# A change to a kernel

A Trainium2 kernel in raw Bass. Each change is traced through the code before it is run; then its result is given, and at the end why.

## The inputs

From the reference program:

~~~python
D_MODEL = 1024
BATCH = 1
SEQ = 256
DEPTH = 2
D_A = 512
CONV_WIDTH = 3
H_B = 4
DK_B = 128
DV_B = 128
D_BK = H_B * DK_B
D_BV = H_B * DV_B
HGRN_CHUNK = 16
G_C = 4
GC_CH = 128
D_C = G_C * GC_CH
SGU_CHUNK = 128
D_FF = 2816
N_EXPERTS = 8
TOP_K = 2
D_FF_EXPERT = 2816
N_DENSE = (DEPTH + 1) // 2
N_MOE = DEPTH // 2
N_IN = 3 * D_A + 2 * D_BK + 2 * D_BV + 2 * D_C + 3 * D_MODEL
EPS = 1e-6
LB_FLOOR = 1e-30
kernel_name = "hybrid_conv_hgrn2_gmlp_moe_adaln"
_drawn_inputs = setup_inputs
def setup_inputs(seed: int = 0) -> dict:
    key = jax.random.key(seed)
    ks = jax.random.split(key, 32)
    f32 = jnp.float32
    def nrm(k, shape, scale):
        return jax.random.normal(k, shape, f32) * scale
    return {
        "x": nrm(ks[0], (BATCH, SEQ, D_MODEL), 1.0),
        "c": nrm(ks[1], (BATCH, D_MODEL), 1.0),
        "ada_w": nrm(ks[2], (DEPTH, D_MODEL, 6 * D_MODEL), D_MODEL ** -0.5),
        "ada_b": nrm(ks[3], (DEPTH, 6 * D_MODEL), 0.02),
        "norm_mix_w": 1.0 + nrm(ks[4], (DEPTH, D_MODEL), 0.02),
        "norm_ffn_w": 1.0 + nrm(ks[5], (DEPTH, D_MODEL), 0.02),
        "w_in": nrm(ks[6], (DEPTH, D_MODEL, N_IN), D_MODEL ** -0.5),
        "conv_w": nrm(ks[7], (DEPTH, CONV_WIDTH, D_A), CONV_WIDTH ** -0.5),
        "hgrn_lb_logits": nrm(ks[8], (DEPTH, D_BK), 0.5),
        "hgrn_norm_w": 1.0 + nrm(ks[9], (DEPTH, D_BV), 0.02),
        "sgu_norm_w": 1.0 + nrm(ks[10], (DEPTH, D_C), 0.02),
        "sgu_w": nrm(ks[11], (DEPTH, G_C, SGU_CHUNK, SGU_CHUNK), SGU_CHUNK ** -0.5),
        "sgu_b": 1.0 + nrm(ks[12], (DEPTH, G_C, SGU_CHUNK), 0.1),
        "w_br_a": nrm(ks[13], (DEPTH, D_A, D_MODEL), D_A ** -0.5),
        "w_br_b": nrm(ks[14], (DEPTH, D_BV, D_MODEL), D_BV ** -0.5),
        "w_br_c": nrm(ks[15], (DEPTH, D_C, D_MODEL), D_C ** -0.5),
        "w_o": nrm(ks[16], (DEPTH, D_MODEL, D_MODEL), D_MODEL ** -0.5),
        "ffn_w1": nrm(ks[17], (N_DENSE, D_MODEL, D_FF), D_MODEL ** -0.5),
        "ffn_w3": nrm(ks[18], (N_DENSE, D_MODEL, D_FF), D_MODEL ** -0.5),
        "ffn_w2": nrm(ks[19], (N_DENSE, D_FF, D_MODEL), D_FF ** -0.5),
        "moe_router_w": nrm(ks[20], (N_MOE, D_MODEL, N_EXPERTS), D_MODEL ** -0.5),
        "moe_router_b": nrm(ks[21], (N_MOE, N_EXPERTS), 0.01),
        "moe_w1": nrm(ks[22], (N_MOE, N_EXPERTS, D_MODEL, D_FF_EXPERT), D_MODEL ** -0.5),
        "moe_w3": nrm(ks[23], (N_MOE, N_EXPERTS, D_MODEL, D_FF_EXPERT), D_MODEL ** -0.5),
        "moe_w2": nrm(ks[24], (N_MOE, N_EXPERTS, D_FF_EXPERT, D_MODEL), D_FF_EXPERT ** -0.5),
        "final_norm_w": 1.0 + nrm(ks[25], (D_MODEL,), 0.02),
    }
def setup_inputs(seed=0):
    import zlib
    import numpy as np
    out = dict(_drawn_inputs(seed))
    spreads = {}
    factors = {'hgrn_lb_logits': 3.821,
     'hgrn_norm_w': 14.009,
     'sgu_norm_w': 17.71,
     'moe_router_b': 33.455,
     'final_norm_w': 7.944,
     'norm_ffn_w': 3.29}
    for name, (base, spread) in spreads.items():
        noise = np.random.default_rng([zlib.crc32(name.encode()), seed]).standard_normal(out[name].shape)
        drawn = base * np.exp(spread * noise) if base else spread * noise
        out[name] = __import__('jax').numpy.asarray(drawn.astype(out[name].dtype))
    for name, factor in factors.items():
        out[name] = (out[name] * factor).astype(out[name].dtype)
    return out
~~~

## The kernel

This version passes the check below. Parts that the changes do not touch are left out, as marked.

~~~python
from contextlib import ExitStack
import concourse.bass as bass
from concourse import mybir
P = 128
F32 = mybir.dt.float32
F32R = mybir.dt.float32r
I32 = mybir.dt.int32
U32 = mybir.dt.uint32
U8 = mybir.dt.uint8
ALU = mybir.AluOpType
ACT = mybir.ActivationFunctionType
AX_X = mybir.AxisListType.X
T = 256
TT = T // P
D = 1024
KD = D // P
HB = 4
FF = 2816
NF = FF // P
NE = 8
DEPTH = 2
EPS = 1e-6
LB_FLOOR = 1e-30
NLEV = 9
CAP = 104
# ... lines 26 to 31 stand in the diff
HEAD_GROUPS = ["f", "q", "ab", "ac", "ah", "i", "v", "u", "g"]
BRANCHES = ["a", "c", "b"]
ADA_B, C_ROW, LB_ROW, NA_ROWS = 0, 96, 104, 112
NMIX, NFFN, CONV, HNW, SNW, NB_ROWS = 0, 16, 32, 56, 64, 72
PIECE = 1024
GROUPS = [list(range(4 * g, min(4 * g + 4, NF))) for g in range(-(-NF // 4))]
HID_PIECES = [8 if len(g) == 4 else 4 for g in GROUPS]
HID = sum(HID_PIECES)
NPC = HID + NF
RAW = 11
SPL = 6
AHEAD = SPL - 1
# ... lines 44 to 52 left out
assert sum(FFN_TAKE) == KD * len(FFN_ADA)
FFN_SUMS = {next(p for p in range(NF // 2) if sum(FFN_TAKE[:p + 1]) >= KD * (n + 1)) + 1: s
            for n, s in enumerate(FFN_ADA)}
# ... lines 56 to 61 stand in the diff
def unit_plan():
    plan = [(("x", j), "A") for j in range(4)] + [(("vec", 0), "A")]
    for l in range(DEPTH):
# ... lines 65 to 68 left out
        for b in BRANCHES:
            plan += [((l, "gate" + b, j), "A") for j in range(4)]
            plan += [((l, "y" + b, j), "D") for j in range(4)]
        plan += [((l, "wo", j), "D") for j in range(4)]
        if l == 0:
# ... lines 74 to 80 stand in the diff
    for l in range(DEPTH):
        plan += [((l, "norm1"), "A")]
        if l == 0:
            plan += [(("ada", 1), "D"), (("ada", 0), "D")]
# ... lines 85 to 94 left out
UNITS = unit_plan()
EVENTS = event_plan()
UNIT_AT = {k: n for n, (k, _) in enumerate(UNITS)}
EVENT_AT = {k: n for n, (k, _) in enumerate(EVENTS)}
def unit_signals():
    used = direct = 0
    signal = {}
    for key, _ in UNITS:
        kind = key[1] if len(key) == 3 and isinstance(key, tuple) else key[0]
        if kind in ("i", "v", "ffn"):
            used += 4 if key[-1] % 2 == 0 else 0
            signal[key] = ("used", used, used)
        elif kind in HEAD_GROUPS or kind in ("gatea", "gateb", "gatec", "wo", "ya", "yb", "yc"):
            used += 1 if kind[0] == "y" else 2
            signal[key] = ("used", used, used)
        else:
            direct += 1
# ... lines 112 to 118 stand in the diff
    def section():
        s = next(sections)
        return [(("ada", k), "ada_w", s // 6, k * P, (s % 6) * D, PIECE) for k in range(KD)]
    for k, (zero, one) in enumerate(zip(section(), section())):
        use = ("mod", k // 2) if k % 2 else ("ada1", k)
        out += [zero, (use,) + one[1:]]
    for l in range(DEPTH):
# ... lines 126 to 135 left out
        for b in BRANCHES:
            gates = [("split", "w_in", l, q * 512, GATE0[b] + 256 * j, 256) for j in range(4) for q in range(2)]
# ... lines 138 to 176 left out
def emptied(plan, upto, who):
    return sum(1 for _, w in plan[:upto + 1] if w == who)
def program(nc, x, c, ada_w, ada_b, norm_mix_w, norm_ffn_w, w_in, conv_w, lb_logits, hgrn_norm_w,
# ... lines 180 to 182 left out
    with ExitStack() as ctx:
        def sb(name, shape, dt=F32):
            return ctx.enter_context(nc.sbuf_tensor(name, shape, dt))
        def sem(name):
            return ctx.enter_context(nc.semaphore(name))
        psU = [ctx.enter_context(nc.psum_tensor(f"psU{i}", [P, 512], F32)) for i in range(4)]
        psA = [ctx.enter_context(nc.psum_tensor(f"psA{i}", [P, 512], F32)) for i in range(4)]
        T_BANKS = [psA[2 * (EVENT_AT["gather0"] % 2) + j] for j in range(2)]
        Y_BANKS = [psA[2 * ((EVENT_AT["gather0"] + 1) % 2) + j] for j in range(2)]
# ... lines 192 to 194 left out
        with ExitStack() as dense:
            hS = dense.enter_context(nc.sbuf_tensor("hS", [P, 2, KD, T], F32R))
            merged = dense.enter_context(nc.sbuf_tensor("merged", [P, KD, T], F32))
# ... lines 198 to 203 left out
        work = sb("work", [P, 10, 1024])
# ... lines 205 to 213 left out
        ident = sb("ident", [P, P])
        ones = sb("ones", [P, P])
        tri = sb("tri", [P, P])
        rstd = sb("rstd", [P, T])
        vst = sb("vst", [P, 8])
        early = sb("early", [P, 4])
        eps = sb("eps", [P, 1])
        small = sb("small", [P, 16])
        iotas = sb("iotas", [P, 2, P], I32)
        rtw = sb("rtw", [P, KD, NE])
        rtb = sb("rtb", [P, NE])
# ... lines 225 to 233 stand in the diff
        FB, KB, QB, GB, QT, KT, ITOK, AB, AC, AH = (work[:, j, :] for j in range(10))
        VTOK, UB, GS, YB, OSQ, OSD = AB, AC, KB, FB, KT, QT
        hidden0 = work[:, 0:6, :].rearrange("p a b -> p (a b)")[:, 0:NF * T].rearrange("p (f t) -> p f t", t=T)
        xrow = sig[:, :, :].rearrange("p a b -> p (a b)").rearrange("p (t d) -> p t d", t=TT)
        stackA = merged[:, 0, 0:P]
        stackB = merged[:, 1, 0:P]
        wrow = AC.rearrange("p (l g s) -> p l g s", l=DEPTH, g=HB)
        htok = work[:, 0:2, :]
# ... lines 242 to 253 stand in the diff
        s_fw = sem("finalw_loaded")
        s_out = sem("out_stored")
# ... lines 256 to 262 left out
        s_unit = sem("unit_ready")
        s_uA = sem("act_unit_emptied")
        s_uD = sem("dve_unit_emptied")
        s_ev = sem("event_ready")
        s_eA = sem("act_event_emptied")
# ... lines 268 to 276 left out
        s_v = sem("dve_step")
# ... lines 278 to 284 left out
        s_yl = sem("branch_input_low")
        s_mh = sem("merged_high")
# ... lines 287 to 313 stand in the diff
            (stackA[ADA_B:ADA_B + 96, :], ada_b.rearrange("l (r p) -> (l r) p", p=P)),
            (stackA[C_ROW:C_ROW + KD, :], c.rearrange("b (r p) -> (b r) p", p=P)),
# ... lines 316 to 330 left out
        def _(sp):
# ... lines 332 to 351 left out
            for pos, (_, name, l, row, col, cols) in enumerate(PIECES):
# ... lines 353 to 355 left out
                src = tensors[name][l, row:row + k * P, col:col + cols].rearrange("(k p) n -> p k n", p=P)
                sp.dma_start(raw[:, pos % RAW, :].rearrange("p (k n) -> p k n", k=k), src) \
                    .then_inc(s_raw[pos % RAW], 16)
            def item_sources(e):
                w1, w3 = (w[0, bass.ds(e, 1)].rearrange("a d f -> (a d) f") for w in (moe_w1, moe_w3))
                w2 = moe_w2[0, bass.ds(e, 1)].rearrange("a f d -> (a f) d")
                src = []
# ... lines 363 to 368 left out
            def load_piece(n, k, src):
                slot = (RAW0 + n) % RAW
                sp.dma_start(raw[:, slot, :].rearrange("p (k n) -> p k n", k=k), src).then_inc(s_raw[slot], 16)
            def first_pieces(i, e):
                for n, (k, src) in enumerate(item_sources(e)[:RAW]):
                    sp.lower_ap(src)
                    who, count = low_part(NPC - RAW + n)
                    sp.wait_ge(s_lo[who], (i - 1) * LOWS[who] + (LOW0[who] + count))
                    load_piece(n, k, src)
            def other_pieces(i, e):
                for n, (k, src) in list(enumerate(item_sources(e)))[RAW:]:
                    sp.lower_ap(src)
                    who, count = low_part(n - RAW)
                    sp.wait_ge(s_lo[who], i * LOWS[who] + (LOW0[who] + count))
                    load_piece(n, k, src)
# ... lines 384 to 389 stand in the diff
            other_pieces(NE - 1, NE - 1)
            sp.wait_ge(s_items, 1)
            n_items = sp.value_load(nitem[0:1, 0:1], min_val=NE, max_val=MAXI)
# ... lines 393 to 397 left out
            for tt in range(TT):
                sp.wait_ge(s_fin, tt + 1)
                sp.dma_start(out[0, tt * P:(tt + 1) * P, :], oacc[:, tt, :]).then_inc(s_out, 16)
            sp.wait_ge(s_out, 16 * TT)
        @block.gpsimd
        def _(pool):
            step = 0
            def link(ins):
                nonlocal step
                step += 1
                ins.then_inc(s_pool, 1)
                pool.wait_ge(s_pool, step)
# ... lines 410 to 427 left out
            def low(n):
                pool.wait_ge(s_hi, n + 1)
                pool.tensor_tensor(split[:, n % SPL, 1, :], raw[:, SPLIT_POS[n] % RAW, :],
                                   split[:, n % SPL, 0, :].bitcast(F32), ALU.subtract).then_inc(s_lo["G"], 1)
            for n in range(NSPLIT):
                if n == (NSPLIT + 2 * NF) // 2:
                    pool.wait_ge(s_ev, EVENT_AT[(0, "o")] + 1)
                    pool.memset(sc[:, :, :, :], 0.0).then_inc(s_sc, 1)
                if LOW[n][0] == "G":
                    low(n)
            pool.wait_ge(s_unit, SIGNAL["mod", 10][1])
# ... lines 439 to 445 stand in the diff
            def open_unit(key):
                n = units[0]
                assert UNITS[n][0] == key, (key, UNITS[n])
                if n >= 4:
                    who = UNITS[n - 4][1]
                    pe.wait_ge(s_uA if who == "A" else s_uD, emptied(UNITS, n - 4, who))
                units[0] += 1
                return psU[n % 4]
            def open_event(key):
                n = events[0]
                assert EVENTS[n][0] == key, (key, EVENTS[n])
                if n >= 2:
                    who = EVENTS[n - 2][1]
                    pe.wait_ge(s_eA if who == "A" else s_eD, emptied(EVENTS, n - 2, who))
                events[0] += 1
                return psA[2 * (n % 2)], psA[2 * (n % 2) + 1]
            def mm(o, a, b, start, stop):
                return pe.matmul(o, a, b, start=start, stop=stop, skip_group_check=True)
# ... lines 464 to 493 left out
            def project_rows(key):
                banks = [open_unit(key(tt)) for tt in range(TT)]
# ... lines 496 to 634 left out
            def dense_ffn():
                for pair in range(NF // 2):
                    banks = [open_unit(("ffn", 2 * pair + m)) for m in range(2)]
# ... lines 638 to 650 left out
                for key in ("down0", "down1"):
                    banks = open_event(key)
# ... lines 653 to 691 left out
            for j in range(4):
# ... lines 693 to 697 left out
                last.then_inc(s_unit, 1)
            pe.wait_ge(s_small, 16 * len(stacks))
            bank = open_unit(("vec", 0))
            pe.transpose(bank[:, 0:NA_ROWS], stackA[0:NA_ROWS, :], ident[0:NA_ROWS, 0:NA_ROWS])
            pe.transpose(bank[:, NA_ROWS:NA_ROWS + NB_ROWS], stackB[0:NB_ROWS, :],
                         ident[0:NB_ROWS, 0:NB_ROWS]).then_inc(s_unit, 1)
# ... lines 704 to 714 stand in the diff
                    if tt == 0:
                        pe.wait_ge(s_hh, 3 * KD // 2 + k // 2 + 1)
                    last = mm(bank[:, tt * NE:(tt + 1) * NE], merged[:, k, tt * P:(tt + 1) * P], rtw[:, k, :],
                              k == 0, k == KD - 1)
            last.then_inc(s_unit, 1)
# ... lines 720 to 725 left out
            mm(bank[:, 2 * NE:3 * NE], ones[:, :], route[:, 0, NE:2 * NE], False, True).then_inc(s_unit, 1)
            for key, src in (("htok", merged), ("xtok", xT)):
                for j in range(4):
                    bank = open_unit((key, j))
                    tt, half = j // 2, j % 2
# ... lines 731 to 733 left out
                    last.then_inc(s_unit, 1)
            pe.wait_ge(s_gw, 1)
            for j in range(2):
# ... lines 737 to 739 left out
                last.then_inc(s_unit, 1)
            def gather(banks):
                for m in range(KD):
                    for tt in range(TT):
# ... lines 744 to 760 stand in the diff
            pe.wait_ge(s_items, 1)
            n_items = pe.value_load(nitem[0:1, 0:1], min_val=NE, max_val=MAXI)
            with pe.Fori(0, n_items) as i:
                def piece(n, stationary, outs):
# ... lines 765 to 770 left out
                    last.then_inc(s_used, 1)
                def turn(g):
                    pe.wait_ge(s_hrow, i * len(GROUPS) + (g + 1))
                    if g >= 2:
                        pe.wait_ge(s_hlo, i * len(GROUPS) + (g - 1))
                    for m in range(len(GROUPS[g])):
                        last = pe.transpose(T_BANKS[g % 2][:, m * CAP:(m + 1) * CAP],
                                            sig[0:CAP, 2 + g % 2, m * P:(m + 1) * P], ident[0:CAP, 0:CAP])
                    last.then_inc(s_turn, 1)
                n = 0
                for g, tiles in enumerate(GROUPS):
# ... lines 782 to 790 stand in the diff
                        per = PIECE // width
                        for q in range(KD // per):
                            piece(n, lambda xs, k: xE[:, xs, k, :],
                                  [(o, q * per + kk, slice(kk * width, (kk + 1) * width),
                                    q == 0 and kk == 0, q == KD // per - 1 and kk == per - 1) for kk in range(per)])
                            n += 1
# ... lines 797 to 823 stand in the diff
        def _(act):
            step = [0]
            def link(ins):
                step[0] += 1
                ins.then_inc(s_a, 1)
                act.wait_ge(s_a, step[0])
            split_now = [0]
            def high_parts(upto):
                for n in range(split_now[0], min(upto, NSPLIT)):
                    pos = SPLIT_POS[n]
                    act.wait_ge(s_raw[pos % RAW], 16 * (pos // RAW + 1))
                    if n >= SPL:
                        act.wait_ge(s_used, n - SPL + 1)
                    copy(split[:, n % SPL, 0, :], raw[:, pos % RAW, :]).then_inc(s_hi, 1)
                split_now[0] = max(split_now[0], min(upto, NSPLIT))
            def unit(key):
                kind, count, used = SIGNAL[key]
                upto = used + AHEAD
                if "gate" in str(key):
                    upto = min(upto, SIGNAL[key[0], key[1], 3][2] + 4)
                elif key[0] == "ffn":
                    upto = min(used + 4, SIGNAL["ffn", NF - 1][2])
                if used:
                    high_parts(upto)
                act.wait_ge(s_used if kind == "used" else s_unit, count)
                return psU[UNIT_AT[key] % 4]
# ... lines 850 to 853 left out
            def copy(o, i):
                return act.activation(o, i, ACT.Copy)
# ... lines 856 to 866 left out
            def norm(l, second):
# ... lines 868 to 884 left out
                for k in range(KD):
# ... lines 886 to 889 left out
                    ins = act.activation(dst, merged[:, k, :], ACT.Identity, bias=mod[:, l, sh:sh + 1])
                    if k % 2:
                        ins.then_inc(s_hh, 1)
            def half(buf, j):
                return buf[:, j * 512:(j + 1) * 512]
            def mixer(l):
# ... lines 896 to 899 left out
                for g in HEAD_GROUPS:
                    for j in range(2):
# ... lines 902 to 916 left out
                        if (g, j) == ("g", 0):
                            banks = event((l, "ostat"))
                            std(half(OSD, 0), banks[0][:, :], P)
                            std(half(OSD, 1), banks[1][:, :], P).then_inc(s_eA, 1)
                        if (g, j) == ("u", 0):
                            banks = event((l, "o"))
                            act.activation(half(OSQ, 0), banks[0][:, :], ACT.Square)
                            act.activation(half(OSQ, 1), banks[1][:, :], ACT.Square).then_inc(s_osq, 1)
                for n, b in enumerate(BRANCHES):
                    for j in range(4):
# ... lines 927 to 934 left out
                        if j == 0:
                            act.wait_ge(s_y, 3 * l + {"a": 1, "c": 2, "b": 3}[b])
                            src = {"a": AH, "c": UB, "b": YB}[b]
# ... lines 938 to 945 left out
            for f in range(NF):
                bank = unit(("ffn", f))
                act.activation(sig[:, f % 4, 0:T], bank[:, 0:T], ACT.Sigmoid).then_inc(s_sig, 1)
            mixer(1)
            def item_high(i, n):
                pos = RAW0 + n
                act.wait_ge(s_raw[pos % RAW], i * (16 * NPC // RAW) + 16 * (pos // RAW + 1))
                act.wait_ge(s_used, i * NPC + (USED0 + n - SPL + 1))
                copy(split[:, (NSPLIT + n) % SPL, 0, :], raw[:, pos % RAW, :]).then_inc(s_hi, 1)
# ... lines 955 to 962 stand in the diff
            for j in range(2):
                copy(g2bc[:, j * 512:(j + 1) * 512], unit(("g2", j))[:, :]).then_inc(s_uA, 1)
            def tokens(banks):
                for j in range(2):
                    last = copy(xE[:, 0, 4 * j:4 * j + 4, :].rearrange("p a b -> p (a b)"), banks[j][:, 0:4 * CAP])
                last.then_inc(s_xhi, 1)
            tokens(event("gather0"))
# ... lines 970 to 980 stand in the diff
                    copy(hidE[:, 0, tiles[0]:tiles[-1] + 1, :].rearrange("p a b -> p (a b)"),
                         T_BANKS[g % 2][:, 0:len(tiles) * CAP]).then_inc(s_hhi, 1)
                for n in range(NPC):
                    if n >= first:
# ... lines 985 to 992 stand in the diff
                        tokens(psU[0:2])
# ... lines 994 to 1001 stand in the diff
                std(vst[:, 2 + tt:3 + tt], vst[:, tt:tt + 1], D).then_inc(s_vst, 1)
        @block.vector
        def _(dve):
            step = [0]
            def link(ins):
                step[0] += 1
                ins.then_inc(s_v, 1)
            def settle():
                dve.wait_ge(s_v, step[0])
# ... lines 1011 to 1018 left out
            def unit(key):
                kind, count, used = SIGNAL[key]
                upto = used + AHEAD - 1
                if key[0] in ("ffn", "mod"):
                    upto = min(upto, SIGNAL["ffn", NF - 1][2])
                if used:
                    low_parts(upto)
                dve.wait_ge(s_used if kind == "used" else s_unit, count)
                return psU[UNIT_AT[key] % 4]
            def unit_done(key):
                dve.wait_ge(s_uD, emptied(UNITS, UNIT_AT[key], "D"))
            def event(key):
                n = EVENT_AT[key]
                dve.wait_ge(s_ev, n + 1)
                return psA[2 * (n % 2)], psA[2 * (n % 2) + 1]
            TTN, TS, STT = dve.tensor_tensor, dve.tensor_scalar, dve.scalar_tensor_tensor
# ... lines 1035 to 1041 stand in the diff
            link(TTN(xor, iotas[:, 0, :], iotas[:, 1, :], ALU.bitwise_xor))
            link(TTN(above, iotas[:, 1, :], iotas[:, 0, :], ALU.is_gt))
            settle()
# ... lines 1045 to 1053 left out
            TTN(lbs[:, 1, 1, :], vecs[:, LB_ROW + HB:LB_ROW + 2 * HB], vecs[:, LB_ROW:LB_ROW + HB],
                ALU.subtract).then_inc(s_lbsig, 1)
# ... lines 1056 to 1326 left out
            for f in range(NF):
# ... lines 1328 to 1332 left out
                if f % 2:
                    pair = f // 2
# ... lines 1335 to 1345 left out
            for e in range(2):
                for m in range(4):
                    if m == 0:
                        dve.wait_ge(s_dn, e + 1)
                        banks = [psA[2 * (EVENT_AT[f"down{e}"] % 2) + b] for b in range(2)]
# ... lines 1351 to 1353 left out
                    ins = STT(xT[:, ch, :], banks[m // 2][:, (m % 2) * T:(m % 2 + 1) * T],
# ... lines 1355 to 1371 left out
            for ch in range(KD):
                ins = TS(g2col[:, ch * P:(ch + 1) * P], ones[:, :], mod[:, 1, 40 + ch:41 + ch], None, ALU.mult)
# ... lines 1374 to 1376 left out
            iota8 = small[:, 8:16]
            def pair(row):
                return route[:, row, :].rearrange("p (t e) -> p t e", t=TT)
            SEL, LG, ONE, TWO, GATE, POS, IDX, TMP, CNT = 0, 1, 2, 3, 4, 5, 6, 7, 11
# ... lines 1381 to 1387 left out
            TTN(cur[:, 0:2], mx8[:, :, 0], mx8[:, :, 1], ALU.subtract).then_inc(s_prob, 1)
# ... lines 1389 to 1393 left out
            for tt in range(TT):
                for row, k in ((ONE, 0), (TWO, 1)):
                    link(TS(route[:, row, tt * NE:(tt + 1) * NE], iota8,
# ... lines 1397 to 1444 stand in the diff
            while shift < NO:
                dst = 4 if src == 3 else 3
                settle()
                link(dve.tensor_copy(ov[:, dst, 0:shift], ov[:, src, 0:shift]))
                link(TTN(ov[:, dst, shift:NO], ov[:, src, shift:NO], ov[:, src, 0:NO - shift], ALU.add))
                src, shift = dst, 2 * shift
            settle()
# ... lines 1452 to 1469 stand in the diff
                    last = TTN(x_lo, banks[j][:, 0:4 * CAP], x_hi.bitcast(F32), ALU.subtract)
                last.then_inc(s_xlo, 1)
            def expert_rows():
                for part in range(2):
                    o = slice(part * 512, (part + 1) * 512)
                    last = TTN(ye[0:CAP, o], Y_BANKS[part][0:CAP, :], g2bc[0:CAP, o], ALU.mult)
                last.then_inc(s_ye, 1)
# ... lines 1477 to 1503 stand in the diff
                    dve.wait_ge(s_hhi, i * len(GROUPS) + (g + 1))
# ... lines 1505 to 1558 stand in the diff
        "sgu_norm_w", "sgu_w", "sgu_b", "w_br_a", "w_br_b", "w_br_c", "w_o", "ffn_w1", "ffn_w3", "ffn_w2",
        "moe_router_w", "moe_router_b", "moe_w1", "moe_w3", "moe_w2", "final_norm_w"]
# ... lines 1561 to 1575 left out
~~~

## The check

Each version is built for the chip and then run in the instruction-level simulator with its race detector on. The run must end, and the outputs must be finite and agree with the reference within bounds. A version can fail by a data race, a semaphore race, a deadlock, NaN or inf, wrong values, a read of memory that it has not written, or a refusal by the build. The simulator fills memory that was never written with NaN and refuses most reads of bytes that still belong to an earlier tile.

## Change 1, to the kernel above

~~~diff
--- before.py
+++ after.py
@@ -26,6 +26,7 @@
 JEX = -(-T // CAP) - 1
 REX = (2 * T) // (CAP + 1)
 MAXI = NE + REX
+ROWS = (MAXI + 1) * CAP
 COLS = {n: 512 * c for c, n in enumerate(["ab", "ac", "ah", "q", "f", "i", "g", "u", "v"])}
 GATE0 = {"a": 4608, "b": 5632, "c": 6656}
 NO_LEVEL = [("f", 0), ("f", 1), ("q", 0), ("q", 1), ("i", 1)]
@@ -56,6 +57,7 @@
 G_END = [sum(HID_PIECES[:g + 1]) for g in range(len(GROUPS))]
 G_W1 = [G_END[g] - HID_PIECES[g] // 2 for g in range(len(GROUPS))]
 GATHER_AT = HID + 8
+LAST_TURN = 2
 def low_part(n):
     return "V", n + 1
 LOWS = {"V": NPC, "G": 0}
@@ -74,7 +76,7 @@
             plan += [(("ffn", j), "D") for j in range(NF)] + [(("mod", s), "D") for s in DOWN_ADA]
     plan += [("logits", "D"), ("rank", "D")]
     plan += [(("htok", j), "A") for j in range(4)] + [(("xtok", j), "A") for j in range(4)]
-    plan += [(("g2", j), "A") for j in range(2)] + [("sel0", "gates")]
+    plan += [(("g2", j), "A") for j in range(2)]
     return plan
 def event_plan():
     plan = []
@@ -112,7 +114,7 @@
             signal[key] = ("direct", direct, used)
     return signal, used
 SIGNAL, NSPLIT = unit_signals()
-USED0 = NSPLIT + 1
+USED0 = NSPLIT
 def dense_pieces():
     sections = iter(ADA_ORDER)
     out = []
@@ -225,9 +227,15 @@
         route = sb("route", [P, 12, 2 * NE])
         cur = sb("cur", [P, 8])
         slots = sb("slots", [P, CAP])
-        items = sb("items", [P, MAXI + 1, 2])
+        items = sb("items", [P, MAXI + 1])
         itemi = sb("itemi", [P, MAXI + 1], I32)
         nitem = sb("nitem", [P, 1], I32)
+        prob = sb("prob", [P, 4])
+        rows = sb("rows", [P, 2, 4])
+        rowi = sb("rowi", [P, 2, 4], U32)
+        chunk = sb("chunk", [P, JEX + 1, NE])
+        lastrow = sb("lastrow", [P, 2])
+        stored = sb("stored", [P, 1])
         mx8 = sb("mx8", [P, 2, 8])
         ix8 = sb("ix8", [P, 2, 8], U32)
         ov = sb("ov", [P, 8, NE * JEX])
@@ -242,12 +250,16 @@
         oacc = work[:, 4:6, :]
         ye = work[:, 6, :]
         scf = sc[:, :, :, :].rearrange("p a b c -> p (a b c)")
-        gwT = scf[:, 0:2 * T].rearrange("p (a t) -> p a t", t=T)
+        gwT = scf[:, 0:T]
         sel = scf[:, 2 * T:2 * T + 4 * CAP].rearrange("p (a t s) -> p a t s", a=2, t=TT)
         ada1 = work[:, 9, :]
         g2bc = work[:, 7, :]
         g2col = work[:, 8, :]
         fwbc = adacc[:, :]
+        xrow1 = work[:, 9, :]
+        yg = work[:, 0:4, :]
+        xrows = nc.dram_tensor("token_rows", (ROWS, D), F32, kind="Internal").ap()
+        yrows = nc.dram_tensor("expert_rows", (ROWS, D), F32, kind="Internal").ap()
         s_small = sem("small_loaded")
         s_x = sem("x_loaded")
         s_more = sem("later_small_loaded")
@@ -287,27 +299,36 @@
         s_ml = sem("merged_low")
         s_mg = sem("merged_ready")
         s_sel = sem("selection_ready")
-        s_gw = sem("gate_rows_ready")
+        s_gw = sem("g2_columns_ready")
+        s_fr = sem("final_reciprocal")
         s_items = sem("items_ready")
         s_prob = sem("top2_prob_ready")
-        s_zero = sem("expert_buffers_zeroed")
+        s_zero = sem("zero_rows_ready")
+        s_fill = sem("dram_rows_zeroed")
+        s_idx = sem("row_indices_ready")
+        s_xst = sem("token_rows_scattered")
+        s_xld = sem("expert_tokens_loaded")
+        s_yst = sem("expert_rows_stored")
+        s_allst = sem("other_items_rows_stored")
+        s_ygl = sem("expert_rows_gathered")
+        s_lastg = sem("last_gates_ready")
         s_rt = sem("routing_ready")
         s_fin = sem("final_rows_ready")
         s_raw = [sem(f"piece{i}_loaded") for i in range(RAW)]
         s_hi = sem("act_high_parts")
         s_lo = {"V": sem("dve_low_parts"), "G": sem("pool_low_parts")}
         s_used = sem("pieces_used")
-        s_silu = sem("hidden_sigmoid_rows")
+        s_silu = sem("hidden_silu_rows")
         s_hrow = sem("hidden_rows_ready")
         s_turn = sem("hidden_rows_turned")
         s_hhi = sem("hidden_high_ready")
         s_hlo = sem("hidden_low_ready")
-        s_gath = sem("tokens_gathered")
+        s_gath = sem("next_tokens_turned")
         s_xhi = sem("tokens_high_ready")
         s_xlo = sem("tokens_low_ready")
         s_sct = sem("scatter_results")
         s_add = sem("scatter_added")
-        s_gate = sem("gate_columns_ready")
+        s_gate = sem("last_gates_turned")
         s_ye = sem("expert_rows_ready")
         block = ctx.enter_context(nc.Block())
         stacks = [
@@ -384,6 +405,11 @@
             for n, (k, src) in enumerate(item_sources(0)[:RAW]):
                 released(RAW0 - RAW + n)
                 load_piece(n, k, src)
+            sp.wait_ge(s_zero, 1)
+            sp.dma_start(xrows.rearrange("(a p) d -> p a d", p=CAP),
+                         ye[0:CAP, :].rearrange("p (a d) -> p a d", a=1).to_broadcast([CAP, MAXI + 1, D])) \
+                .then_inc(s_fill, 16)
+            sp.dma_start(yrows[ROWS - 1:ROWS, :], ye[0:1, :]).then_inc(s_yst, 16)
             with sp.Fori(0, NE - 1) as e:
                 other_pieces(e, e)
                 first_pieces(e + 1, e + 1)
@@ -439,7 +465,32 @@
             pool.dma_start(fwbc, final_norm_w.rearrange("(a d) -> a d", a=1).to_broadcast([P, D])).then_inc(s_fw, 16)
             pool.wait_ge(s_uD, emptied(UNITS, UNIT_AT[(1, "wo", 3)], "D"))
             pool.memset(ye, 0.0).then_inc(s_zero, 1)
-            pool.memset(gwT[:, 0, :], 0.0).then_inc(s_zero, 1)
+            pool.wait_ge(s_idx, 1)
+            pool.wait_ge(s_uA, emptied(UNITS, UNIT_AT[("htok", 3)], "A"))
+            pool.wait_ge(s_fill, 16)
+            for k in range(2):
+                for tt in range(TT):
+                    pool.indirect_dma_start(xrows, bass.IndirectOffsetOnAxis(rowi[:, 0, 2 * k + tt:2 * k + tt + 1], 0),
+                                            htok[:, tt, :], None).then_inc(s_xst, 16)
+            pool.wait_ge(s_xst, 64)
+            pool.dma_start(xrow1[0:CAP, :], xrows[CAP:2 * CAP, :]).then_inc(s_xld, 16)
+            pool.wait_ge(s_items, 1)
+            n_items = pool.value_load(nitem[0:1, 0:1], min_val=NE, max_val=MAXI)
+            with pool.Fori(0, n_items - 1) as i:
+                pool.wait_ge(s_gath, i + 1)
+                pool.dma_start(xrow1[0:CAP, :], xrows.rearrange("(a p) d -> a p d", p=CAP)[bass.ds(i + 2, 1)]
+                               .rearrange("a p d -> (a p) d")).then_inc(s_xld, 16)
+                pool.wait_ge(s_ye, i + 2)
+                pool.dma_start(yrows.rearrange("(a p) d -> a p d", p=CAP)[bass.ds(i, 1)]
+                               .rearrange("a p d -> (a p) d"), ye[0:CAP, :]).then_inc(s_yst, 16)
+            pool.wait_ge(s_yst, n_items * 16)
+            pool.tensor_tensor(stored[:, :], ones[:, 0:1], ones[:, 0:1], ALU.add).then_inc(s_allst, 1)
+            pool.wait_ge(s_allst, 1)
+            for k in range(2):
+                for tt in range(TT):
+                    pool.indirect_dma_start(yg[:, 2 * k + tt, :], None, yrows,
+                                            bass.IndirectOffsetOnAxis(rowi[:, 1, 2 * k + tt:2 * k + tt + 1], 0)) \
+                        .then_inc(s_ygl, 16)
         @block.tensor
         def _(pe):
             units, events, pieces, direct = [0], [0], [0], [0]
@@ -704,11 +755,6 @@
             mixer(0)
             dense_ffn()
             mixer(1)
-            pe.wait_ge(s_zero, 2)
-            pe.wait_ge(s_eA, emptied(EVENTS, EVENT_AT[(1, "norm2")], "A"))
-            for half in range(2):
-                last = mm(Y_BANKS[half][0:CAP, :], gwT[:, 0, 0:CAP], ye[:, half * 512:(half + 1) * 512], True, True)
-            last.then_inc(s_used, 1)
             bank = open_unit("logits")
             for tt in range(TT):
                 for k in range(KD):
@@ -744,17 +790,21 @@
                         last = mm(banks[m // 4][:, (m % 4) * CAP:(m % 4 + 1) * CAP], htok[:, tt, m * P:(m + 1) * P],
                                   sel[:, 0, tt, :], tt == 0, tt == 1)
                 return last
+            def turn_tokens(banks):
+                for m in range(KD):
+                    last = pe.transpose(banks[m // 4][:, (m % 4) * CAP:(m % 4 + 1) * CAP],
+                                        xrow1[0:CAP, m * P:(m + 1) * P], ident[0:CAP, 0:CAP])
+                return last
             def turn_gates(bank):
                 for tt in range(TT):
                     last = pe.transpose(bank[0:CAP, tt * P:(tt + 1) * P], sel[:, 1, tt, :], ident[:, :])
                 return last
             def scatter(j):
                 tt, half = j // 2, j % 2
-                mm(psU[j][:, :], gwT[0:CAP, 0, tt * P:(tt + 1) * P], ye[0:CAP, half * 512:(half + 1) * 512],
+                mm(psU[j][:, :], gwT[0:CAP, tt * P:(tt + 1) * P], ye[0:CAP, half * 512:(half + 1) * 512],
                    True, True).then_inc(s_sct, 1)
             pe.wait_ge(s_sel, 1)
             pe.wait_ge(s_uA, emptied(UNITS, UNIT_AT[("htok", 3)], "A"))
-            turn_gates(open_unit("sel0")).then_inc(s_unit, 1)
             gather(open_event("gather0")).then_inc(s_ev, 1)
             assert (units[0], events[0], pieces[0], direct[0]) == (len(UNITS), len(EVENTS), NSPLIT, len(DIRECT_POS))
             pe.wait_ge(s_uA, emptied(UNITS, len(UNITS), "A"))
@@ -782,9 +832,7 @@
                     width = len(tiles) * P
                     if g == 0:
                         pe.wait_ge(s_xlo, i + 1)
-                    elif g == 1:
-                        pe.wait_ge(s_gate, i + 1)
-                    else:
+                    elif g > 1:
                         pe.wait_ge(s_hrow, i * len(GROUPS) + (g - 1))
                     for which in range(2):
                         o = psU[2 * (g % 2) + which][0:CAP, 0:width]
@@ -797,27 +845,23 @@
                     if g:
                         turn(g - 1)
                 pe.wait_ge(s_ye, i + 1)
-                for j in range(2):
-                    scatter(j)
-                turn(len(GROUPS) - 1)
-                for j in range(2, 4):
-                    scatter(j)
-                pe.wait_ge(s_sel, i + 2)
-                pe.wait_ge(s_add, i * 4 + 1)
-                turn_gates(psU[0]).then_inc(s_sct, 1)
                 for f in range(NF):
+                    if f == LAST_TURN:
+                        turn(len(GROUPS) - 1)
                     if n == GATHER_AT:
-                        pe.wait_ge(s_gate, i + 2)
-                        gather(psU[0:2]).then_inc(s_gath, 1)
+                        pe.wait_ge(s_xld, (i + 1) * 16)
+                        turn_tokens(psU[0:2]).then_inc(s_gath, 1)
                     if f % 4 == 0:
                         pe.wait_ge(s_hlo, i * len(GROUPS) + (f // 4 + 1))
                     piece(n, lambda xs, k: hidE[:, xs, k, :],
                           [(Y_BANKS[half][0:CAP, :], f, slice(half * 512, (half + 1) * 512), f == 0, f == NF - 1)
                            for half in range(2)])
                     n += 1
+            pe.wait_ge(s_xlo, n_items + 1)
+            pe.wait_ge(s_lastg, 2)
+            turn_gates(psU[0]).then_inc(s_gate, 1)
+            pe.wait_ge(s_gate, 2)
             pe.wait_ge(s_ye, n_items + 1)
-            pe.wait_ge(s_gate, n_items + 1)
-            pe.wait_ge(s_xlo, n_items + 1)
             for j in range(4):
                 scatter(j)
         @block.scalar
@@ -955,8 +999,8 @@
             for n in range(SPL):
                 item_high(0, n)
             act.wait_ge(s_prob, 1)
-            act.activation(cur[:, 2:4], cur[:, 0:2], ACT.Sigmoid)
-            act.activation(cur[:, 4:6], cur[:, 0:2], ACT.Sigmoid, scale=-1.0).then_inc(s_prob, 1)
+            act.activation(prob[:, 0:2], cur[:, 0:2], ACT.Sigmoid)
+            act.activation(prob[:, 2:4], cur[:, 0:2], ACT.Sigmoid, scale=-1.0).then_inc(s_prob, 1)
             for key, dst in (("htok", htok), ("xtok", oacc)):
                 for j in range(4):
                     copy(dst[:, j // 2, (j % 2) * 512:(j % 2 + 1) * 512], unit((key, j))[:, :]).then_inc(s_uA, 1)
@@ -970,11 +1014,11 @@
             act.wait_ge(s_items, 1)
             n_items = act.value_load(nitem[0:1, 0:1], min_val=NE, max_val=MAXI)
             def item(i, first):
-                def sigmoid_rows(g):
+                def silu_rows(g):
                     width = len(GROUPS[g]) * P
                     act.wait_ge(s_used, i * NPC + (USED0 + G_W1[g]))
                     act.activation(sig[0:CAP, g % 2, 0:width], psU[2 * (g % 2)][0:CAP, 0:width],
-                                   ACT.Sigmoid).then_inc(s_silu, 1)
+                                   ACT.Silu).then_inc(s_silu, 1)
                 def tiles_high(g):
                     tiles = GROUPS[g]
                     act.wait_ge(s_turn, i * len(GROUPS) + (g + 1))
@@ -985,8 +1029,8 @@
                         item_high(i, n)
                     for g in range(len(GROUPS)):
                         if n == G_W1[g] - 1 + AHEAD:
-                            sigmoid_rows(g)
-                        if n == (G_END[g + 1] - 1 + AHEAD if g < len(GROUPS) - 1 else HID + AHEAD):
+                            silu_rows(g)
+                        if n == (G_END[g + 1] - 1 + AHEAD if g < len(GROUPS) - 1 else HID + LAST_TURN - 1 + AHEAD):
                             tiles_high(g)
                     if n == GATHER_AT - 1 + AHEAD:
                         act.wait_ge(s_gath, i + 1)
@@ -994,8 +1038,10 @@
             item(0, SPL)
             with act.Fori(1, n_items) as i:
                 item(i, 0)
+            act.wait_ge(s_gate, 1)
+            copy(gwT[0:CAP, :], psU[0][0:CAP, 0:T]).then_inc(s_gate, 1)
             for tt in range(TT):
-                act.wait_ge(s_add, n_items * 4 + (2 * tt + 2))
+                act.wait_ge(s_add, 2 * tt + 2)
                 act.activation(work[:, 8 + tt, :], oacc[:, tt, :], ACT.Square, accum_out=vst[:, tt:tt + 1]).then_inc(s_a, 1)
                 step[0] += 1
                 act.wait_ge(s_a, step[0])
@@ -1035,7 +1081,7 @@
             BV = NA_ROWS
             link(dve.memset(eps[:, :], EPS))
             link(dve.memset(work[:, 4:6, :], 0.0))
-            link(dve.memset(items[:, :, :], 0.0))
+            link(dve.memset(items[:, :], 0.0))
             dve.wait_ge(s_const, 9)
             xor = work[:, 0, 0:P].bitcast(I32)
             above = work[:, 1, 0:P]
@@ -1397,48 +1443,20 @@
                             route[:, IDX, tt * NE + k:tt * NE + k + 1], None, ALU.is_equal))
             settle()
             TTN(route[:, SEL, :], route[:, ONE, :], route[:, TWO, :], ALU.add).then_inc(s_rt, 1)
-            dve.wait_ge(s_prob, 2)
-            for tt in range(TT):
-                o = slice(tt * NE, (tt + 1) * NE)
-                link(TS(route[:, TMP, o], route[:, ONE, o], cur[:, 2 + tt:3 + tt], None, ALU.mult))
-            settle()
-            for tt in range(TT):
-                o = slice(tt * NE, (tt + 1) * NE)
-                link(STT(route[:, GATE, o], route[:, TWO, o], cur[:, 4 + tt:5 + tt], route[:, TMP, o],
-                         ALU.mult, ALU.add))
             dve.wait_ge(s_rt, 1)
             bank = unit("rank")
             link(TTN(route[:, POS, :], bank[:, 0:2 * NE], route[:, SEL, :], ALU.mult))
             dve.tensor_copy(route[:, CNT, 0:NE], bank[:, 2 * NE:3 * NE]).then_inc(s_uD, 1)
-            both = route[:, GATE:POS + 1, :].rearrange("p r (t e) -> p (r t) e", t=TT)
-            picked = route[:, TMP:TMP + 3, :].rearrange("p r e -> p (r e)")[:, 0:4 * NE] \
-                .rearrange("p (r e) -> p r e", e=NE)
-            hot = route[:, 10, 0:NE]
-            def select(row, last, link, settle):
-                if last is not None:
-                    dve.wait_ge(s_sel, last)
-                link(dve.tensor_copy(cur[:, 6:8], row))
-                settle()
-                link(TS(hot, iota8, cur[:, 6:7], None, ALU.is_equal))
-                settle()
-                link(TTN(picked, both, route[:, 10:11, 0:NE].to_broadcast([P, 4, NE]), ALU.mult))
-                settle()
-                link(dve.reduce_sum(cur[:, 0:4], picked, AX_X))
-                settle()
-                link(TS(cur[:, 4:6], cur[:, 2:4], cur[:, 7:8], None, ALU.subtract))
-                settle()
-                for tt in range(TT):
-                    link(TS(sel[:, 0, tt, :], slots[:, :], cur[:, 4 + tt:5 + tt], None, ALU.is_equal))
-                    ins = TS(sel[:, 1, tt, :], slots[:, :], cur[:, 4 + tt:5 + tt], cur[:, tt:tt + 1],
-                             ALU.is_equal, ALU.mult)
-                    if tt == 0:
-                        link(ins)
-                ins.then_inc(s_sel, 1)
-            select(items[:, 0, :], None, link, settle)
+            settle()
+            for tt in range(TT):
+                ins = TS(sel[:, 0, tt, :], slots[:, :], route[:, POS, tt * NE:tt * NE + 1], None, ALU.is_equal)
+                if tt == 0:
+                    link(ins)
+            ins.then_inc(s_sel, 1)
             unit_done("rank")
             NO = NE * JEX
-            link(dve.memset(items[:, MAXI, 0:1], -1.0))
-            link(dve.tensor_copy(items[:, 0:NE, 0], iota8))
+            link(dve.memset(items[:, MAXI:MAXI + 1], -1.0))
+            link(dve.tensor_copy(items[:, 0:NE], iota8))
             for j in range(JEX):
                 link(TS(ov[:, 2, j * NE:(j + 1) * NE], route[:, CNT, 0:NE], float(CAP * (j + 1)), None, ALU.is_gt))
             src, shift = 2, 1
@@ -1452,18 +1470,61 @@
             for r in range(REX):
                 link(STT(ov[:, 5, :], ov[:, src, :], float(r + 1), ov[:, 2, :], ALU.is_equal, ALU.mult))
                 settle()
-                for col in range(2):
-                    link(TTN(ov[:, 6 + col, :], ov[:, 5, :], ov[:, col, :], ALU.mult))
-                settle()
-                for col in range(2):
-                    link(dve.reduce_sum(items[:, NE + r, col:col + 1], ov[:, 6 + col, :], AX_X))
+                link(TTN(ov[:, 6, :], ov[:, 5, :], ov[:, 0, :], ALU.mult))
+                settle()
+                link(dve.reduce_sum(items[:, NE + r:NE + r + 1], ov[:, 6, :], AX_X))
             settle()
-            link(TS(items[:, NE:MAXI, 0], items[:, NE:MAXI, 0], -1.0, None, ALU.add))
+            link(TS(items[:, NE:MAXI], items[:, NE:MAXI], -1.0, None, ALU.add))
             link(TS(nitem[:, :], ov[:, src, NO - 1:NO], float(NE), None, ALU.add))
             settle()
-            dve.tensor_copy(itemi[:, :], items[:, :, 0]).then_inc(s_items, 1)
-            bank = unit("sel0")
-            dve.tensor_copy(gwT[0:CAP, 1, :], bank[0:CAP, 0:T]).then_inc(s_gate, 1)
+            dve.tensor_copy(itemi[:, :], items[:, :]).then_inc(s_items, 1)
+            def row_numbers():
+                link(TS(chunk[:, 0, :], iota8, float(CAP), -1.0, ALU.mult, ALU.add))
+                for j in range(1, JEX + 1):
+                    link(TS(chunk[:, j, :], ov[:, src, (j - 1) * NE:j * NE], float(CAP), float(CAP * (NE - 1 - j) - 1),
+                            ALU.mult, ALU.add))
+                settle()
+                for j in range(JEX, 0, -1):
+                    link(TTN(chunk[:, j, :], chunk[:, j, :], chunk[:, j - 1, :], ALU.subtract))
+                    settle()
+                base = [chunk[:, j:j + 1, :].to_broadcast([P, TT, NE]) for j in range(JEX + 1)]
+                link(TTN(pair(GATE), pair(POS), base[0], ALU.add))
+                settle()
+                for j in range(1, JEX + 1):
+                    link(TS(route[:, TMP, :], route[:, POS, :], float(CAP * j), None, ALU.is_gt))
+                    settle()
+                    link(TTN(pair(TMP), pair(TMP), base[j], ALU.mult))
+                    settle()
+                    link(TTN(route[:, GATE, :], route[:, GATE, :], route[:, TMP, :], ALU.add))
+                    settle()
+                link(TTN(route[:, TMP:TMP + 2, :], route[:, ONE:TWO + 1, :],
+                         route[:, GATE:GATE + 1, :].to_broadcast([P, 2, 2 * NE]), ALU.mult))
+                settle()
+                link(dve.reduce_sum(rows[:, 0, :], route[:, TMP:TMP + 2, :].rearrange("p k (t e) -> p (k t) e", t=TT),
+                                    AX_X))
+                settle()
+                dve.tensor_copy(rowi[:, 0, :], rows[:, 0, :]).then_inc(s_idx, 1)
+            def early_rows():
+                for c in range(2):
+                    link(TS(lastrow[:, c:c + 1], ov[:, src, NO - 1:NO], float(CAP), float(CAP * (NE - 1) - c),
+                            ALU.mult, ALU.add))
+                settle()
+                link(TS(route[:, TMP, 0:4], rows[:, 0, :], lastrow[:, 0:1], None, ALU.is_lt))
+                link(TS(rows[:, 1, :], rows[:, 0, :], -float(ROWS - 1), None, ALU.add))
+                settle()
+                link(TTN(rows[:, 1, :], rows[:, 1, :], route[:, TMP, 0:4], ALU.mult))
+                settle()
+                link(TS(rowi[:, 1, :], rows[:, 1, :], float(ROWS - 1), None, ALU.add))
+                link(TS(route[:, TMP, 4:8], rows[:, 0, :], lastrow[:, 1:2], None, ALU.subtract))
+                dve.wait_ge(s_prob, 2)
+                settle()
+            def last_gates(tt):
+                for k in range(2):
+                    c = 2 * k + tt
+                    link(TS(sel[:, 1, tt, :] if k == 0 else sel[:, 0, tt, :], slots[:, :], route[:, TMP, 4 + c:5 + c],
+                            prob[:, c:c + 1], ALU.is_equal, ALU.mult))
+                settle()
+                TTN(sel[:, 1, tt, :], sel[:, 1, tt, :], sel[:, 0, tt, :], ALU.add).then_inc(s_lastg, 1)
             def tokens_low(banks):
                 for j in range(2):
                     x_hi, x_lo = (xE[:, part, 4 * j:4 * j + 4, :].rearrange("p a b -> p (a b)") for part in range(2))
@@ -1477,27 +1538,15 @@
             dve.wait_ge(s_uA, emptied(UNITS, len(UNITS), "A"))
             dve.wait_ge(s_xhi, 1)
             tokens_low(event("gather0"))
-            dve.wait_ge(s_zero, 2)
             dve.wait_ge(s_items, 1)
             n_items = dve.value_load(nitem[0:1, 0:1], min_val=NE, max_val=MAXI)
-            before = step[0]
-            STEPS = len(GROUPS) + 9
             def item(i, first):
-                n_link = [0]
-                def ilink(ins):
-                    n_link[0] += 1
-                    ins.then_inc(s_v, 1)
-                def isettle():
-                    dve.wait_ge(s_v, i * STEPS + (before + n_link[0]))
                 def hidden_rows(g):
                     width = len(GROUPS[g]) * P
-                    one = psU[2 * (g % 2)][0:CAP, 0:width]
                     three = psU[2 * (g % 2) + 1][0:CAP, 0:width]
                     dve.wait_ge(s_silu, i * len(GROUPS) + (g + 1))
                     s = sig[0:CAP, g % 2, 0:width]
-                    ilink(TTN(s, s, one, ALU.mult))
                     dve.wait_ge(s_used, i * NPC + (USED0 + G_END[g]))
-                    isettle()
                     TTN(sig[0:CAP, 2 + g % 2, 0:width], s, three, ALU.mult).then_inc(s_hrow, 1)
                 def tiles_low(g):
                     tiles = GROUPS[g]
@@ -1505,54 +1554,52 @@
                     h_hi, h_lo = (hidE[:, part, tiles[0]:tiles[-1] + 1, :].rearrange("p a b -> p (a b)")
                                   for part in range(2))
                     TTN(h_lo, T_BANKS[g % 2][:, 0:len(tiles) * CAP], h_hi.bitcast(F32), ALU.subtract).then_inc(s_hlo, 1)
-                def add_rows(j):
-                    dve.wait_ge(s_sct, i * 5 + (j + 1))
-                    o = oacc[:, j // 2, (j % 2) * 512:(j % 2 + 1) * 512]
-                    TTN(o, o, psU[j][:, :], ALU.add).then_inc(s_add, 1)
                 LAST = len(GROUPS) - 1
                 for n in range(NPC):
                     if n >= first:
                         item_low(i, n)
-                    if n == AHEAD - 1:
+                    if first and n == G_END[0]:
+                        row_numbers()
+                    if first and n == G_END[1]:
+                        early_rows()
+                    if first and n in (G_END[2], G_END[3]):
+                        last_gates(int(n == G_END[3]))
+                    if first and n == AHEAD - 1:
+                        dve.wait_ge(s_fill, 16)
+                        dve.memset(ye[0:CAP, 0:1], 0.0).then_inc(s_ye, 1)
+                    if not first and n == AHEAD - 1:
                         dve.wait_ge(s_used, i * NPC + USED0)
+                        dve.wait_ge(s_yst, i * 16)
                         expert_rows()
                     for g in range(len(GROUPS)):
                         if n == G_END[g] + 3:
                             hidden_rows(g)
-                        if n == (G_END[g + 1] if g < LAST else HID + 1) + 3:
+                        if n == (G_END[g + 1] if g < LAST else HID + LAST_TURN) + 3:
                             tiles_low(g)
-                    if n == G_END[0] + 5:
-                        select(items[:, bass.ds(i + 1, 1), :].rearrange("p a b -> p (a b)"), i + 1, ilink, isettle)
-                    if n == HID + 3:
-                        for j in range(2):
-                            add_rows(j)
-                    if n == HID + 4:
-                        for j in range(2, 4):
-                            add_rows(j)
-                        dve.wait_ge(s_add, i * 4 + 4)
-                        ilink(dve.tensor_copy(gwT[0:CAP, 0, :], gwT[0:CAP, 1, :]))
-                        isettle()
-                        dve.wait_ge(s_sct, i * 5 + 5)
-                        dve.tensor_copy(gwT[0:CAP, 1, :], psU[0][0:CAP, 0:T]).then_inc(s_gate, 1)
                     if n == GATHER_AT + 4:
                         dve.wait_ge(s_xhi, i + 2)
                         tokens_low(psU[0:2])
-                assert n_link[0] == STEPS, n_link
             item(0, SPL - 2)
             with dve.Fori(1, n_items) as i:
                 item(i, 0)
-            dve.wait_ge(s_v, n_items * STEPS + before)
+            dve.wait_ge(s_ygl, 64)
+            for k in range(2):
+                for tt in range(TT):
+                    c = 2 * k + tt
+                    link(STT(oacc[:, tt, :], yg[:, c, :], prob[:, c:c + 1], oacc[:, tt, :], ALU.mult, ALU.add))
+                settle()
             dve.wait_ge(s_used, n_items * NPC + USED0)
+            dve.wait_ge(s_yst, n_items * 16)
             expert_rows()
             for j in range(4):
-                dve.wait_ge(s_sct, n_items * 5 + (j + 1))
+                dve.wait_ge(s_sct, j + 1)
                 o = oacc[:, j // 2, (j % 2) * 512:(j % 2 + 1) * 512]
                 TTN(o, o, psU[j][:, :], ALU.add).then_inc(s_add, 1)
             dve.wait_ge(s_fw, 16)
             for tt in range(TT):
                 dve.wait_ge(s_vst, 2 * TT + tt + 1)
-                dve.reciprocal(vst[:, 4 + tt:5 + tt], vst[:, 2 + tt:3 + tt]).then_inc(s_gw, 1)
-                dve.wait_ge(s_gw, 2 + tt)
+                dve.reciprocal(vst[:, 4 + tt:5 + tt], vst[:, 2 + tt:3 + tt]).then_inc(s_fr, 1)
+                dve.wait_ge(s_fr, 1 + tt)
                 STT(oacc[:, tt, :], oacc[:, tt, :], vst[:, 4 + tt:5 + tt], fwbc, ALU.mult,
                     ALU.mult).then_inc(s_fin, 1)
 _INS = ["x", "c", "ada_w", "ada_b", "norm_mix_w", "norm_ffn_w", "w_in", "conv_w", "hgrn_lb_logits", "hgrn_norm_w",
~~~

### Trace

1. Hunks in order.
 - Constants: `ROWS = (MAXI + 1) * CAP`, `LAST_TURN = 2`, unit `sel0` dropped, `USED0 = NSPLIT`.
 - Buffers: `items` loses its second column. New are `prob`, `rows`, `rowi`, `chunk`, `lastrow`, `stored`. `gwT` becomes one row, `xrow1` is work row 9, `yg` is work rows 0 to 3, and DRAM gains `xrows` and `yrows`.
 - Semaphores: `s_fill`, `s_idx`, `s_xst`, `s_xld`, `s_yst`, `s_allst`, `s_ygl`, `s_lastg`, `s_fr` are new.
 - SP: two DMAs out of `ye`, on `s_fill` and `s_yst`.
 - Pool: scatters, a loop of loads and stores, a final gather.
 - PE: the dummy matmul and per-item scatters go; `turn_tokens` and a final `turn_gates` come.
 - ACT: Silu, `prob`, a `gwT` copy.
 - DVE: `select` goes; row arithmetic, `last_gates`, a memset of one `ye` column and a final combine come.

2. Numbers. CAP=104, JEX=2, REX=4, MAXI=12, ROWS=1352. There are six groups, HID=44, NPC=66, G_END=8,16,24,32,40,44, GATHER_AT=52. The removed dummy matmul was the one extra `s_used`, so `USED0 = NSPLIT` is consistent.

3. Do the row numbers match the item order? Chunk 0 of expert e gives 104e-1+pos, which is slot pos-1 of item e. For chunk j the item is 8+rank-1, so the row is 104·rank+104(7-j)-1+pos, exactly the `float(CAP * (NE - 1 - j) - 1)` term. The descending subtraction makes differences, and `is_gt` CAP·j adds them back. The largest row stays inside block 11, and block 12 holds only zeros. The values agree.

4. Early rows. `lastrow` column 0 is (n_items-1)·104; lower rows gather from `yrows`, the others are sent to 1351, the zero row. Column 1 is one less, so the difference is a 1-based slot, as POS compared with `slots` needs. Pool stores blocks 0 to n_items-2, so each gathered row has a writer.

5. Pool loop trips. The first load, of block 1, makes `s_xld` 16, and PE in item 0 waits for 16. Iteration 0 waits `s_gath` 1, loads block 2, waits `s_ye` 2 and stores block 0. The last iteration, n_items-2, loads block n_items (at most 12, zero-filled) and waits `s_ye` n_items, which DVE raises in item n_items-1. PE's last wait is n_items·16 loads, one initial plus n_items-1. No trip is short.

6. Does the PE order block itself? With `f == LAST_TURN` PE needs `s_hrow` 6 after 46 pieces. DVE makes it at n=47, whose high part needs 42 used pieces. ACT's last `tiles_high` is at n=50, after high part 50, which needs 45 used. PE asks for `s_hlo` 6 only at f=20. At n=52 PE needs the token load, whose `s_idx` comes from DVE at n=8. ACT waits `s_gath` at n=56 after needing 51 used pieces. There is no cycle.

7. PSUM banks. Group 1 of the next item overwrites psU[2] and psU[3], last read by group 5, and the final `turn` already waited for that `s_hrow`. psU[0] and psU[1] are held by `s_xlo`. In the item loop `T_BANKS` are first written after `s_xlo` 1. `Y_BANKS` lost the explicit `s_eA` wait, yet PE waits `s_hh` for the second norm's outputs, which ACT makes after emptying that event. Silu now leaves ACT alone reading the W1 bank, and `s_hrow` follows `s_silu`. The final `turn_gates(psU[0])` waits `s_xlo`, and scatter waits for `s_gate` 2.

8. Other buffers. `prob` is separate from `cur`, and its reader waits `s_prob` 2. `last_gates` overwrites `sel[:, 0]` after gather0 was consumed, since `s_xhi` 1 was waited. `rowi[:, 1]` is settled inside `early_rows`, before the `s_ye` 2 that Pool waits for. `yg` covers `htok`, whose scatters finished at `s_xst` 64. The SBUF growth is under 200 bytes per partition.

9. Who touches `ye`? Pool zeroes it and raises `s_zero`. SP then issues two readers:
 `xrows... <- ye[0:CAP, :]` with `.then_inc(s_fill, 16)`, and
 `sp.dma_start(yrows[ROWS - 1:ROWS, :], ye[0:1, :]).then_inc(s_yst, 16)`.
 For later items, DVE waits `s_yst` i·16 before `expert_rows`. At i=1 that is the zero row; at i=2 it is the zero row plus store 0. So later trips are covered, and the two issuers of `s_yst` are ordered through `s_ye`.

10. And item 0? At n=4 with `first` 4, DVE runs `dve.wait_ge(s_fill, 16)` and then `dve.memset(ye[0:CAP, 0:1], 0.0).then_inc(s_ye, 1)`. This writes partition 0, column 0, which the second DMA reads as part of `ye[0:1, :]`. Is the zero-row DMA finished by then? `s_fill` speaks only for the first DMA. The zero-row DMA was issued later, and by the Trainium skill's "DMA: Bandwidth & Descriptors" page only the full 16 says that a DMA's data has landed; nothing orders DMAs across the 16 engines. Even FIFO order would put the second after the first, so `s_fill` at 16 could not cover it.

11. Is there an indirect edge? DVE has waited `s_hi` for item piece 4, whose raw load is among the eleven issued before the fill. It also waited `s_xhi` 1, `s_items` and `s_uA`; none of these follow the zero-row DMA. Pieces with n≥11, issued by SP afterwards, are not needed at n=4. Pool waits `s_fill` before scattering, not `s_yst`. The first consumer of `s_yst` is DVE in item 1. The read and the write of `ye[0, 0]` are therefore unordered. Both bytes are zero, so the value cannot go wrong, but it is still an unordered pair of accesses.

12. Remaining places. The four scatters write distinct rows of `xrows` after `s_fill`, as different token/expert pairs have different slots. The gathers wait for `s_allst`. The final `oacc` additions settle between k=0 and k=1, and ACT's Square waits `s_add` 2 and 4. Nothing else fails here.

13. Weighing. Arithmetic, counts and banks hold. The one open place is the column memset of `ye` in item 0 against the `yrows` zero-row DMA, guarded by `s_fill` where the reader signals `s_yst`. A detector that follows semaphores should report it. The doubt is that in simulated time the small DMA probably ended long before, with equal values. The forecast is a data race on `ye`.

Verdict before the run: it fails with a data race (chance of passing: 36 in 100).

### Result

The version failed with a data race.

~~~text
RaceCondition: Single-core race (core 0)
WRITE(work) without proper synchronization with prior op READ(work) that updates expert_rows_stored to 16, but this WRITE only waited on expert_rows_stored >= 0. The prior op is SDMA packets on HWDGE queue of SP (qSPDynamicHW) engines 0 (#335 on engine 0).
Prior Instruction I-711 :  SP DMACopy out=[dt.float32@expert_rows_set+1383424:[[1024, 1], [1, 1024]]] in=[dt.float32@work_set+6144:[[10240, 1], [1, 1024]]] queue=qSPDynamicHW mode=Copy oob_is_err=True cce_op=AluOpType.bypass single_packet=False ant_dge_precooked=True  update:S[expert_rows_stored]+=16
Current Instruction I-11662 : DVE Memset wait:S[dram_rows_zeroed]>=16 out=[dt.float32@work_set+6144:[[10240, 104], [1, 1]]] mode=Const constant=0  update:S[expert_rows_ready]++1
~~~

## Trying a fix

Step 10 found this. I-711 is SP's zero-row DMA, reading `ye[0:1, :]` and signalling `expert_rows_stored`; I-11662 is DVE's item 0 memset, waiting only for `dram_rows_zeroed`. It also needs `s_yst` at 16. Later items already wait for `s_yst`.

~~~diff
--- before.py
+++ after.py
@@ -1567,4 +1567,5 @@
                     if first and n == AHEAD - 1:
                         dve.wait_ge(s_fill, 16)
+                        dve.wait_ge(s_yst, 16)
                         dve.memset(ye[0:CAP, 0:1], 0.0).then_inc(s_ye, 1)
                     if not first and n == AHEAD - 1:
~~~

Both SP reads of `ye` now finish before the memset. SP needs only `s_zero` between the two DMAs, so no new cycle appears. Pool's first store waits for `s_ye` at 2, raised after this wait, so its increment cannot disturb the count. The total stays n_items times 16. The remaining risk is what the early stop hid: the four scatters in flight together into `xrows`, the row conversion and the final gathers. A pass is likelier than not. Chance of passing: 74 in 100.

The patched version stopped with an error in the simulator.

~~~text
RuntimeError: Attempt to update semaphore #148 expert_rows_stored in software dma but it must start at 0 and instead its value is 16
~~~

### A second try, on top of the first

The first try's cause stands: the race is gone, and a second fault that it hid now shows. `expert_rows_stored` is `s_yst`. SP's zero-row DMA, added by the change, raises it to 16 through the hardware queue. Its first software DMA is Pool's store of block 0 in `pool.Fori(0, n_items - 1)`, behind `s_ye` at 2. DVE's memset brings `s_ye` to 1 and item 1 brings it to 2, so by then `s_yst` already holds the message's 16, where a software DMA must find 0. A repair has to keep SP off `s_yst`. Issuing the zero row from Pool, after `s_zero`, makes all updates software ones and keeps every count. Moving it to `s_fill` instead would change each `s_yst` wait. No other new semaphore mixes printed SP and Pool DMAs.

~~~diff
--- before.py
+++ after.py
@@ -410,5 +410,4 @@
                          ye[0:CAP, :].rearrange("p (a d) -> p a d", a=1).to_broadcast([CAP, MAXI + 1, D])) \
                 .then_inc(s_fill, 16)
-            sp.dma_start(yrows[ROWS - 1:ROWS, :], ye[0:1, :]).then_inc(s_yst, 16)
             with sp.Fori(0, NE - 1) as e:
                 other_pieces(e, e)
@@ -466,4 +465,6 @@
             pool.wait_ge(s_uD, emptied(UNITS, UNIT_AT[(1, "wo", 3)], "D"))
             pool.memset(ye, 0.0).then_inc(s_zero, 1)
+            pool.wait_ge(s_zero, 1)
+            pool.dma_start(yrows[ROWS - 1:ROWS, :], ye[0:1, :]).then_inc(s_yst, 16)
             pool.wait_ge(s_idx, 1)
             pool.wait_ge(s_uA, emptied(UNITS, UNIT_AT[("htok", 3)], "A"))
~~~

`s_yst` is 0 when Pool issues the zero row, and later stores continue the same software count. The new `s_zero` wait orders the memset before Pool's read, and DVE's wait for 16 still protects `ye`. Stores remain ordered through `s_ye`, with n_items times 16 in total. The message came at the first store, so item 0 and the scatters had probably run. The later stores, the indirect gathers and the final combine remain unproven. Chance of passing: 78 in 100.

The patched version passed the check.

The run confirms that both orders hold in the simulator; the patched version was not run on a chip. The patch cures both faults. It gives up only SP as issuer of the zero row, and Pool now waits for its own memset before issuing it. The first try's "SP needs only `s_zero` between the two DMAs" is wrong: that wait stood before both. The second try's "A repair has to keep SP off `s_yst`" is too strict: giving either side, SP's zero row or Pool's stores, its own semaphore, with the waits changed to match, would also meet the message. No printed line shows another place to mend.

## Why change 1 failed

A compute engine that next writes a buffer read by SP's DMAs has to be ordered after every one of those reads, by a wait of its own or through one that it follows. The Trainium skill's DMA page says that only a DMA's full count shows it finished, and nothing before the memset had waited for the zero-row DMA's count. Before the change no printed DMA read `ye`.

The second fault's rule comes from the simulator, which wants the semaphore at 0 when a software DMA first updates it. The same page is close: a DMA semaphore is to be dedicated, and 0 at its first DMA use. That first use was SP's, at 0, so the refusal at Pool's store is the simulator's. Order through `s_ye` does not supply that.

On a chip (not run) this pair does no harm by the code: the word is already 0.0 and the memset writes 0.0. The first differing write, `expert_rows` in item 1, waits `s_yst` 16. That count can come only from the zero-row DMA, since Pool's store 0 waits `s_ye` 2, raised after it.

The trace in hindsight. Steps 10 and 11 decided it, and both hold. The first report settles step 11's search for an indirect edge, and step 13's doubt whether equal zeros or an early finish would spare the pair: they do not. Step 9 rightly ordered the two issuers of `s_yst`, but did not ask whether they may share it, and step 12's "Nothing else fails here" fell to the first try's run. Step 7's claim that ACT fills the norm outputs after emptying that event rests on left-out lines. The piece counts, row numbers and banks recur unchanged in the patched version, whose pass supports them in the simulator only.

To carry over. When two DMAs read one buffer and signal different semaphores, check that the next writer of that buffer is ordered after both, by its own waits or through others, even if it rewrites the same value: the detector judges order, not contents. Check too that a semaphore is still 0 when a DMA of Pool first updates it; an earlier increment by SP's DMA breaks that.
